# Mamba-2 layer: RMSNorm, input projection, chunked scan, gated output projection, final norm

A Trainium2 kernel in Tile, and a series of changes to it. Each change is traced through the code, then its result is given.

The kernel splits float32 operands into high and low F32R parts and forms the `wi` and output projections from three matmuls per K tile. An opening loop projects B and C of group 0, then a loop over the other 78 projection tiles runs 16 steps each, and a table `ev` of steps places the decay, state and gating work of the 32 units between the matmuls. PE and SP follow the code order through `MANUAL`, while scalar and vector work is ordered by the scheduler, and all semaphores come from tracked tile accesses. Gated outputs go to DRAM in `yscr`, their squares are summed in `sx`, and an output loop over seven blocks and a final pass over the eighth accumulate into four `acc` tiles. Weights stream through `raw`, `hi` and `lo` slots, and the row factor `ry`, the residual `x` and the final norm are applied on the way out.

## The inputs

The reference program's inputs, by name, type and shape:

~~~text
x: float32 [1, 512, 2048]
ln_g: float32 [1, 2048]
final_g: float32 [2048]
ssm_w_in: float32 [1, 2048, 10304]
ssm_conv_w: float32 [1, 4, 6144]
ssm_conv_b: float32 [1, 6144]
ssm_dt_bias: float32 [1, 64]
ssm_a_log: float32 [1, 64]
ssm_d: float32 [1, 64]
ssm_norm_g: float32 [1, 4096]
ssm_w_out: float32 [1, 4096, 2048]
pool_w_in: float32 [0, 2048, 8192]
pool_w_group: float32 [0, 4, 1024, 1024]
pool_scale: float32 [0, 4096]
pool_w_out: float32 [0, 4096, 2048]
~~~

## The kernel

This version passes the check below.

~~~python
from contextlib import ExitStack
import numpy as np
import concourse.bass as bass
import concourse.tile as tile
from concourse import mybir
from concourse._compat import with_exitstack
from concourse.masks import make_identity
F32 = mybir.dt.float32
F32R = mybir.dt.float32r
AF = mybir.ActivationFunctionType
ALU = mybir.AluOpType
MANUAL = {mybir.EngineType.PE, mybir.EngineType.SP}
P = 128
L = 512
DM = 2048
KT = DM // P
DI = 4096
G = 8
H = 64
HD = 64
NC = L // P
UPG = 4
NU = G * UPG
EPS = 1e-6
@with_exitstack
def mamba_layer(ctx: ExitStack, tc: tile.TileContext, d: dict, out: bass.AP):
    nc = tc.nc
    V, S, T, Q = nc.vector, nc.scalar, nc.tensor, nc.gpsimd
    sl = slice(None)
    ctx.enter_context(tc.manual_schedule(engines=MANUAL))
    const = ctx.enter_context(tc.tile_pool(name="const", bufs=1))
    wp = ctx.enter_context(tc.tile_pool(name="wp", bufs=3))
    yp0 = ctx.enter_context(tc.tile_pool(name="yp0", bufs=2))
    dram = ctx.enter_context(tc.tile_pool(name="dram", bufs=1, space=bass.MemoryType.DRAM))
    def psum(name, bufs):
        return tc.tile_pool(name=name, bufs=bufs, space=bass.MemoryType.PSUM)
    ps_mm = ctx.enter_context(psum("ps_mm", 2))
    ph1 = ExitStack()
    sp = ph1.enter_context(tc.tile_pool(name="ssd", bufs=1))
    phx = ExitStack()
    xp = phx.enter_context(tc.tile_pool(name="xhat", bufs=1, side="right"))
    ps_tr = ph1.enter_context(psum("ps_tr", 2))
    ps_yd = ph1.enter_context(psum("ps_yd", 1))
    ps_yo = ph1.enter_context(psum("ps_yo", 1))
    ps_st = ph1.enter_context(psum("ps_st", 1))
    lng = const.tile([P, KT], F32, name="lng")
    S.dma_start(lng, d["lng"])
    one = const.tile([P, 1], F32, name="one")
    V.memset(one, 1.0)
    S.activation(one, one, AF.Identity)
    par = const.tile([P, 48 * 5 + 2 * NU], F32, name="par")
    convw = par[:, 0:192].rearrange("p (t k) -> p t k", k=4)
    convb = par[:, 192:240]
    dskip = par[:, 240:240 + NU]
    ng = par[:, 240 + NU:240 + 2 * NU]
    dab = const.tile([P, 2 * H], F32, name="dab")
    dtb, expa = dab[:, 0:H], dab[:, H:2 * H]
    def load_piece(src, shape, parts=1):
        raw = wp.tile(shape, F32, name="raw", bufs=2)
        n = shape[1] // parts
        for i in range(parts):
            nc.sync.dma_start(raw[:, i * n:(i + 1) * n, :], src[:, i * n:(i + 1) * n, :])
        return raw
    def split_piece(raw, shape, parts=1, pool=None):
        pool = pool or wp
        hi = pool.tile(shape, F32R, name="hi")
        lo = pool.tile(shape, F32R, name="lo")
        n = shape[1] // parts
        for i in range(parts):
            c = slice(i * n, (i + 1) * n)
            S.copy(out=hi[:, c, :], in_=raw[:, c, :])
            V.tensor_tensor(out=lo[:, c, :], in0=raw[:, c, :], in1=hi[:, c, :], op=ALU.subtract)
        return hi, lo
    def rsqrt_small(dst, ssq, pool, n, width, tag, bufs=1):
        v = pool.tile([P, width], F32, name=f"{tag}_v", bufs=bufs)
        V.tensor_scalar(out=v, in0=ssq, scalar1=1.0 / n, scalar2=EPS, op0=ALU.mult, op1=ALU.add)
        r = pool.tile([P, width], F32, name=f"{tag}_r", bufs=bufs)
        S.activation(r, v, AF.Sqrt)
        V.reciprocal(r, r)
        t = pool.tile([P, width], F32, name=f"{tag}_t", bufs=bufs)
        V.tensor_tensor(out=t, in0=r, in1=r, op=ALU.mult)
        V.tensor_tensor(out=t, in0=t, in1=v, op=ALU.mult)
        V.tensor_scalar(out=t, in0=t, scalar1=-0.5, scalar2=1.5, op0=ALU.mult, op1=ALU.add)
        V.tensor_tensor(out=dst, in0=r, in1=t, op=ALU.mult)
    yscr = [dram.tile([P, UPG, L], F32, name=f"yscr{g}") for g in range(G)]
    cscr = dram.tile([H, L], F32, name="cscr")
    escr = dram.tile([H, 2 * P], F32, name="escr")
    seq = [("B", 0), ("C", 0)]
    for u in range(NU):
        if u % UPG == UPG - 1 and u + 1 < NU:
            seq += [("B", (u + 1) // UPG), ("C", (u + 1) // UPG)]
        seq += [("x", u), ("z", u)]
    tile_of = {"z": 0, "x": 32, "B": 64, "C": 72}
    at = {s: i for i, s in enumerate(seq)}
    WSH = [P, 8, P]
    OSH = [P, 2, L]
    NP = 2 * len(seq)
    pieces = {}
    def w_src(n):
        kind, i = seq[n // 2]
        return d["wi"][tile_of[kind] + i, :, (n % 2) * 8:(n % 2) * 8 + 8, :]
    def get_piece(n):
        if n in pieces:
            return
        if n < NP:
            pieces[n] = split_piece(load_piece(w_src(n), WSH), WSH)
        else:
            kb, s, k2 = (n - NP) // 8, (n - NP) // 2 % 4, n % 2
            if kb < G - 1:
                pieces[n] = split_piece(load_piece(d["wo"][kb, s, :, 2 * k2:2 * k2 + 2, :], OSH), OSH, 1,
                                        op if n % 4 == 3 else wp)
    xh = [xp.tile([P, L], F32R, name=f"xh{k}") for k in range(KT)]
    xl = [xp.tile([P, L], F32R, name=f"xl{k}") for k in range(KT)]
    xr2 = [sp.tile([P, L + 3], F32, name=f"xr{i}") for i in range(2)]
    xbuf = [("csb", 2, 0), ("csb", 2, 0), ("m", 1, 0), ("msh", 1, 0), ("msl", 1, 0)]
    def load_x(k2):
        name, bufs, _ = xbuf[k2 % 5]
        raw = sp.tile([P, 2, L], F32, name=name, bufs=bufs)
        n = 2 if k2 else 1
        for j in range(0, 2, n):
            nc.sync.dma_start(raw[:, j:j + n, :], d["xT"][:, 2 * k2 + j:2 * k2 + j + n, :])
        return raw
    def split_x(k2, raw):
        for j in range(2):
            k = 2 * k2 + j
            S.activation(xh[k], raw[:, j, :], AF.Identity, scale=lng[:, k:k + 1])
            V.scalar_tensor_tensor(out=xl[k], in0=raw[:, j, :], scalar=lng[:, k:k + 1],
                                   in1=xh[k].bitcast(F32), op0=ALU.mult, op1=ALU.subtract)
    sx = const.tile([P, L], F32, name="sx")
    sqs = []
    sqbuf = [(n, 2) for n in ("xs", "bc", "y", "z", "csth", "cstl") for _ in range(2)] + \
        [(n, 1) for n in ("xd", "xdth", "xdtl", "bsh")]
    def square_x(k2, raw):
        for j in range(2):
            name, bufs = sqbuf[2 * k2 + j]
            sq = sp.tile([P, L], F32, name=name, bufs=bufs)
            S.activation(sq, raw[:, j, :], AF.Square)
            sqs.append(sq)
    def add_x(k):
        if k == 0:
            V.tensor_tensor(out=sx, in0=sqs[0], in1=sqs[1], op=ALU.add)
        elif k > 1:
            V.tensor_tensor(out=sx, in0=sx, in1=sqs[k], op=ALU.add)
    def mm_k(ps, w, k8, k):
        hi, lo = w
        T.matmul(ps, hi[:, k8, :], xh[k], start=k == 0, stop=False)
        T.matmul(ps, hi[:, k8, :], xl[k], start=False, stop=False)
        T.matmul(ps, lo[:, k8, :], xh[k], start=False, stop=k == KT - 1)
    ps_bc = ps_yd.tile([P, 2, L], F32, name="yd")
    w0, raws, xraw = {}, {}, {}
    def bc_raw(t, half):
        raws[t, half] = wp.tile(WSH, F32, name="raw", bufs=2)
        pool, a, b = (yp0, "yh", "yl") if t and half else (wp, "hi", "lo")
        w0[t, half] = (pool.tile(WSH, F32R, name=a), pool.tile(WSH, F32R, name=b))
    def bc_load(t, half, c):
        nc.sync.dma_start(raws[t, half][:, c, :], w_src(2 * t + half)[:, c, :])
    def bc_split(t, half, c):
        raw, (hi, lo) = raws[t, half], w0[t, half]
        S.copy(out=hi[:, c, :], in_=raw[:, c, :])
        V.tensor_tensor(out=lo[:, c, :], in0=raw[:, c, :], in1=hi[:, c, :], op=ALU.subtract)
    q0, q1 = slice(0, 4), slice(4, 8)
    for t in range(2):
        bc_raw(t, 0)
    bc_load(0, 0, q0)
    xraw[0] = load_x(0)
    bc_load(1, 0, q0)
    xraw[1] = load_x(1)
    bc_load(0, 0, q1)
    bc_load(1, 0, q1)
    xraw[2] = load_x(2)
    for k in range(KT):
        if k == 0:
            bc_split(0, 0, q0)
            split_x(0, xraw[0])
            bc_split(1, 0, q0)
        elif k % 2 == 0:
            split_x(k // 2, xraw[k // 2])
        if k % 2 == 0:
            square_x(k // 2, xraw.pop(k // 2))
        if k == 2:
            for t in range(2):
                bc_split(t, 0, q1)
            xraw[3] = load_x(3)
        if k == 4:
            for t in range(2):
                bc_raw(t, 1)
                bc_load(t, 1, sl)
                if t == 0:
                    xraw[4] = load_x(4)
            xraw[5] = load_x(5)
        if k == 6:
            for t in range(2):
                bc_split(t, 1, q0)
            xraw[6] = load_x(6)
            xraw[7] = load_x(7)
        if k == 8:
            for t in range(2):
                bc_split(t, 1, q1)
        if k == 10:
            nc.sync.dma_start(par, d["par"])
            get_piece(4)
            nc.sync.dma_start(dab, d["dab"].partition_broadcast(P))
        if k == 12:
            get_piece(5)
        for t in range(2):
            mm_k(ps_bc[:, t, :], w0[t, k // 8], k % 8, k)
    ident = const.tile([P, P], F32, name="ident")
    make_identity(nc, ident)
    mask = const.tile([P, 3, P], F32, name="mask")
    Q.memset(mask, 1.0)
    for i in (0, 2):
        Q.affine_select(out=mask[:, i, :], in_=mask[:, i, :], compare_op=ALU.is_ge, fill=0.0, base=0,
                        pattern=[[1, P]], channel_multiplier=-1)
    tri = mask[:, 0, :]
    ones = const.tile([P, P], F32, name="ones")
    Q.memset(ones, 1.0)
    for x in xr2:
        Q.memset(x[:, 0:3], 0.0)
    rtok = const.tile([P, NC], F32, name="rtok")
    rbc = const.tile([P, L], F32, name="rbc")
    def x_norm():
        pssq = ps_tr.tile([P, L], F32, name="tr")
        for c in range(NC):
            T.matmul(pssq[:, c:c + 1], sx[:, c * P:(c + 1) * P], ones[:, 0:1], start=True, stop=True)
        rsqrt_small(rtok, pssq[:, 0:NC], const, DM, NC, "rx")
        diag = sp.tile([P, NC, P], F32, name="z", bufs=2)
        for c in range(NC):
            V.tensor_scalar(out=diag[:, c, :], in0=ident, scalar1=rtok[:, c:c + 1], scalar2=None, op0=ALU.mult)
        def rest():
            prb = ps_tr.tile([P, L], F32, name="tr")
            for c in range(NC):
                T.matmul(prb[:, c * P:(c + 1) * P], ones, diag[:, c, :], start=True, stop=True)
            V.tensor_copy(out=rbc, in_=prb)
        return rest
    dt = const.tile([P, NC, H], F32, name="dt")
    cs = const.tile([P, NC, H], F32, name="cs")
    wl = const.tile([P, NC, H], F32, name="wl")
    win = const.tile([P, 2, H], F32, name="win")
    dts = {}
    def dt_load():
        wd = load_piece(d["wdt"], [P, KT, HD])
        wa = [sp.tile([P, KT // 2, P], F32R, name=n) for n in ("msh", "msl")]
        for i in range(2):
            c = slice(i * 8, i * 8 + 8)
            S.copy(out=wa[i][:, :, 0:H], in_=wd[:, c, :])
            V.tensor_tensor(out=wa[i][:, :, H:P], in0=wd[:, c, :], in1=wa[i][:, :, 0:H], op=ALU.subtract)
        dts["w"] = wa
    def dt_mm():
        ps = ps_tr.tile([P, L], F32, name="tr")
        for k in range(KT):
            w = dts["w"][k // 8][:, k % 8, :]
            T.matmul(ps, w, xh[k], start=k == 0, stop=False)
            T.matmul(ps, w, xl[k], start=False, stop=k == KT - 1)
        dr = sp.tile([P, L], F32, name="y", bufs=2)
        V.tensor_tensor(out=dr, in0=ps, in1=rbc, op=ALU.mult)
        dts["r"] = dr
    def dt_softplus():
        pt = ps_tr.tile([P, NC, P], F32, name="tr")
        for c in range(NC):
            T.transpose(pt[:, c, :], dts["r"][:, c * P:(c + 1) * P], ident)
        t0 = sp.tile([P, NC, H], F32, name="z", bufs=2)
        t1 = sp.tile([P, NC, H], F32, name="y", bufs=2)
        t2 = sp.tile([P, NC, H], F32, name="z", bufs=2)
        V.tensor_tensor(out=t0, in0=pt[:, :, 0:H], in1=dtb.unsqueeze(1).to_broadcast([P, NC, H]), op=ALU.add)
        V.tensor_tensor(out=t0, in0=pt[:, :, H:P], in1=t0, op=ALU.add)
        V.scalar_tensor_tensor(out=t1, in0=t0, scalar=-1.0, in1=t0, op0=ALU.mult, op1=ALU.max)
        S.activation(t1, t1, AF.Exp, scale=-1.0)
        V.tensor_scalar(out=t2, in0=t1, scalar1=2.0, scalar2=None, op0=ALU.add)
        V.reciprocal(t2, t2)
        V.tensor_tensor(out=t1, in0=t1, in1=t2, op=ALU.mult)
        V.tensor_tensor(out=t2, in0=t1, in1=t1, op=ALU.mult)
        q = sp.tile([P, NC, H], F32, name="y", bufs=2)
        V.tensor_scalar(out=q, in0=t2, scalar1=1.0 / 17, scalar2=None, op0=ALU.mult)
        for n in (15, 13, 11, 9, 7, 5, 3):
            V.scalar_tensor_tensor(out=q, in0=q, scalar=1.0 / n, in1=t2, op0=ALU.add, op1=ALU.mult)
        V.scalar_tensor_tensor(out=q, in0=q, scalar=1.0, in1=t1, op0=ALU.add, op1=ALU.mult)
        V.tensor_scalar(out=t0, in0=t0, scalar1=0.0, scalar2=None, op0=ALU.max)
        V.scalar_tensor_tensor(out=dt, in0=q, scalar=2.0, in1=t0, op0=ALU.mult, op1=ALU.add)
        S.activation(expa, expa, AF.Exp)
        V.scalar_tensor_tensor(out=t1, in0=dt, scalar=-1.0, in1=expa.unsqueeze(1).to_broadcast([P, NC, H]),
                               op0=ALU.mult, op1=ALU.mult)
        dts["a"] = t1
    def dt_sums():
        pc = ps_tr.tile([P, NC, H], F32, name="tr")
        T.matmul(pc, tri, dts["a"], start=True, stop=True)
        V.tensor_copy(out=cs, in_=pc)
        pl = ps_tr.tile([P, NC, H], F32, name="tr")
        T.matmul(pl, ones, dts["a"], start=True, stop=True)
        V.tensor_tensor(out=wl, in0=pl, in1=cs, op=ALU.subtract)
        V.tensor_tensor(out=win[:, 0, :], in0=pl[:, 1, :], in1=wl[:, 0, :], op=ALU.add)
        V.tensor_copy(out=win[:, 1, :], in_=wl[:, 1, :])
        S.activation(win, win, AF.Exp)
    def dt_spread():
        pct = ps_tr.tile([H, NC, P], F32, name="tr")
        for c in range(NC):
            T.transpose(pct[:, c, :], cs[:, c, :], ident)
        cst = sp.tile([H, NC, P], F32, name="xd")
        V.tensor_copy(out=cst, in_=pct)
        nc.sync.dma_start(cscr, cst.rearrange("h c l -> h (c l)"))
        ec = sp.tile([H, 2, P], F32, name="y", bufs=2)
        S.activation(ec[:, 0, :], cst[:, 2, :], AF.Exp)
        S.activation(ec[:, 1, :], cst[:, 3, :], AF.Exp, bias=cst[:, 2, P - 1:P])
        nc.sync.dma_start(escr, ec.rearrange("h c l -> h (c l)"))
    nconv = [0]
    def conv_silu(ps, t, name, bufs):
        xr = xr2[nconv[0] % 2]
        nconv[0] += 1
        V.tensor_tensor(out=xr[:, 3:L + 3], in0=ps, in1=rbc, op=ALU.mult)
        ca = sp.tile([P, L], F32, name=name, bufs=bufs)
        V.tensor_scalar(out=ca, in0=xr[:, 3:L + 3], scalar1=convw[:, t, 3:4], scalar2=convb[:, t:t + 1],
                        op0=ALU.mult, op1=ALU.add)
        for k in range(3):
            V.scalar_tensor_tensor(out=ca, in0=xr[:, k:k + L], scalar=convw[:, t, k:k + 1], in1=ca,
                                   op0=ALU.mult, op1=ALU.add)
        S.activation(ca, ca, AF.Silu)
        return ca
    def split(src, shape, name, bufs=1):
        hi = sp.tile(shape, F32R, name=name + "h", bufs=bufs)
        lo = sp.tile(shape, F32R, name=name + "l", bufs=bufs)
        S.copy(out=hi, in_=src)
        V.tensor_tensor(out=lo, in0=src, in1=hi, op=ALU.subtract)
        return hi, lo
    def mm3(o, a, b, sa, sb):
        T.matmul(o, a[0][sa], b[0][sb], start=True, stop=False)
        T.matmul(o, a[0][sa], b[1][sb], start=False, stop=False)
        T.matmul(o, a[1][sa], b[0][sb], start=False, stop=True)
    gr = [dict() for _ in range(G)]
    un = [dict() for _ in range(NU)]
    def g_b(g, ps):
        gr[g]["Bs"] = conv_silu(ps, 32 + g, "bc", 2)
        gr[g]["B"] = split(gr[g]["Bs"], [P, L], "bs")
    def g_bt(g):
        pbt = ps_tr.tile([P, 2, P], F32, name="tr")
        for c in range(2):
            T.transpose(pbt[:, c, :], gr[g]["Bs"][:, c * P:(c + 1) * P], ident)
        gr[g]["Bt"] = split(pbt, [P, 2, P], "bt", 2)
    def g_c(g, ps):
        gr[g]["C"] = split(conv_silu(ps, 40 + g, "bc", 2), [P, L], "cst", 2)
    def g_cb(g):
        cbm = sp.tile([P, 2, 3, P], F32, name="cbm")
        for i in range(2):
            pcb = ps_tr.tile([P, 3, P], F32, name="tr")
            s0 = slice(i * 2 * P, i * 2 * P + P)
            s1 = slice(i * 2 * P + P, (i + 1) * 2 * P)
            l2 = slice(i * 2 * P, (i + 1) * 2 * P)
            mm3(pcb[:, 0:2, :], gr[g]["B"], gr[g]["C"], (sl, s0), (sl, l2))
            mm3(pcb[:, 2, :], gr[g]["B"], gr[g]["C"], (sl, s1), (sl, s1))
            V.tensor_tensor(out=cbm[:, i], in0=pcb, in1=mask, op=ALU.mult)
        gr[g]["cbm"] = cbm
    def u_load(u):
        csb = sp.tile([P, 2, L], F32, name="csb", bufs=2)
        nc.sync.dma_start(csb, cscr[2 * u:2 * u + 2, :].partition_broadcast(P))
        ecs = sp.tile([P, 2 * P], F32, name="ecs", bufs=3)
        for hh in range(2):
            nc.sync.dma_start(ecs[hh * HD:hh * HD + HD, :], escr[2 * u + hh, :].partition_broadcast(HD))
        un[u]["csb"], un[u]["ecs"] = csb, ecs
    def u_decay(u):
        csb, h0, cbm = un[u]["csb"], 2 * u, gr[u // UPG]["cbm"]
        m = sp.tile([P, 2, 6 * P], F32, name="m")
        ma = m[:, :, 0:4 * P].rearrange("p c (h l) -> p c h l", h=2)
        mb = m[:, :, 4 * P:6 * P].rearrange("p c (h l) -> p c h l", h=2)
        for i in range(2):
            for hh in range(2):
                h = h0 + hh
                la = csb[:, hh, i * 2 * P:i * 2 * P + P]
                lb = csb[:, hh, i * 2 * P + P:(i + 1) * 2 * P]
                V.tensor_scalar(out=ma[:, i, hh, 0:P], in0=la, scalar1=cs[:, 2 * i, h:h + 1], scalar2=0.0,
                                op0=ALU.subtract, op1=ALU.min)
                V.tensor_scalar(out=ma[:, i, hh, P:2 * P], in0=lb, scalar1=wl[:, 2 * i, h:h + 1], scalar2=0.0,
                                op0=ALU.add, op1=ALU.min)
                V.tensor_scalar(out=mb[:, i, hh, :], in0=lb, scalar1=cs[:, 2 * i + 1, h:h + 1], scalar2=0.0,
                                op0=ALU.subtract, op1=ALU.min)
        S.activation(m, m, AF.Exp)
        for i in range(2):
            V.tensor_tensor(out=ma[:, i], in0=ma[:, i], op=ALU.mult,
                            in1=cbm[:, i, 0:2, :].rearrange("p b l -> p (b l)").unsqueeze(1).to_broadcast([P, 2, 2 * P]))
            V.tensor_tensor(out=mb[:, i], in0=mb[:, i], op=ALU.mult,
                            in1=cbm[:, i, 2, :].unsqueeze(1).to_broadcast([P, 2, P]))
        un[u]["ms"] = split(m, [P, 2, 6 * P], "ms")
    def u_x(u, ps):
        un[u]["xs"] = conv_silu(ps, u, "xs", 2)
    def u_xt(u):
        xs, h0 = un[u]["xs"], 2 * u
        pt = ps_tr.tile([P, NC, 2, HD], F32, name="tr")
        for c in range(NC):
            T.transpose(pt[:, c], xs[:, c * P:(c + 1) * P], ident)
        xd = sp.tile([P, NC, 2, HD], F32, name="xd")
        V.tensor_tensor(out=xd, in0=pt, in1=dt[:, :, h0:h0 + 2].unsqueeze(3).to_broadcast([P, NC, 2, HD]),
                        op=ALU.mult)
        xw = sp.tile([P, 2, 2, HD], F32, name="xw")
        V.tensor_tensor(out=xw, in0=xd[:, 0:2],
                        in1=win[:, :, h0:h0 + 2].unsqueeze(3).to_broadcast([P, 2, 2, HD]), op=ALU.mult)
        un[u]["xws"] = split(xw, [P, 2, 2, HD], "xws")
        un[u]["xdt"] = split(xd, [P, NC, 2, HD], "xdt")
    def u_state(u):
        pst = ps_st.tile([P, 2 * HD], F32, name="st")
        Bt, xw = gr[u // UPG]["Bt"], un[u]["xws"]
        terms = [(Bt[0], xw[0]), (Bt[0], xw[1]), (Bt[1], xw[0])]
        for c in range(2):
            for i, (a, b) in enumerate(terms):
                T.matmul(pst, a[:, c, :], b[:, c].rearrange("p h d -> p (h d)"), start=c + i == 0, stop=c + i == 3)
        un[u]["sts"] = split(pst, [P, 2 * HD], "sts")
    def u_yd(u, i):
        if i == 0:
            un[u]["pyd"] = ps_yd.tile([P, 2, 2, 2 * P], F32, name="yd")
        pyd, xs = un[u]["pyd"], un[u]["xs"]
        x, m = un[u]["xdt"], un[u]["ms"]
        terms = [(x[0], m[0]), (x[0], m[1]), (x[1], m[0])]
        for j, (a, b) in enumerate(terms):
            T.matmul(pyd[:, i].rearrange("p h l -> p (h l)"), a[:, 2 * i].rearrange("p h d -> p (h d)"),
                     b[:, i, 0:4 * P], start=j == 0, stop=False)
        for j, (a, b) in enumerate(terms):
            T.matmul(pyd[:, i, :, P:2 * P], a[:, 2 * i + 1].rearrange("p h d -> p (h d)"),
                     b[:, i, 4 * P:6 * P].rearrange("p (h l) -> p h l", h=2), start=False, stop=j == 2)
        if i == 1:
            y = sp.tile([P, L], F32, name="y", bufs=2)
            for hh in range(2):
                r = slice(hh * HD, hh * HD + HD)
                V.scalar_tensor_tensor(out=y[r].rearrange("p (c l) -> p c l", c=2),
                                       in0=xs[r].rearrange("p (c l) -> p c l", c=2),
                                       scalar=dskip[r, u:u + 1], in1=pyd[r, :, hh, :],
                                       op0=ALU.mult, op1=ALU.add)
            un[u]["y"] = y
    def u_z(u, ps):
        z = sp.tile([P, L], F32, name="z", bufs=2)
        V.tensor_tensor(out=z, in0=ps, in1=rbc, op=ALU.mult)
        S.activation(z, z, AF.Silu)
        un[u]["z"] = z
    def u_yo(u):
        y, ecs = un[u]["y"], un[u]["ecs"]
        pyo = ps_yo.tile([P, 2 * P], F32, name="yo")
        mm3(pyo, un[u]["sts"], gr[u // UPG]["C"], (sl,), (sl, slice(2 * P, L)))
        V.tensor_tensor(out=ecs, in0=pyo, in1=ecs, op=ALU.mult)
        V.tensor_tensor(out=y[:, 2 * P:L], in0=y[:, 2 * P:L], in1=ecs, op=ALU.add)
        V.tensor_tensor(out=y, in0=y, in1=un[u]["z"], op=ALU.mult)
        nc.sync.dma_start(yscr[u // UPG][:, u % UPG, :], y)
        sq = un[u]["z"]
        if u == 0:
            S.activation(sx, y, AF.Square)
        else:
            S.activation(sq, y, AF.Square)
            V.tensor_tensor(out=sx, in0=sx, in1=sq, op=ALU.add)
    ev = {}
    def add(step, f, *a):
        ev.setdefault(step, []).append((f, a))
    for g in range(G):
        b = at["B", g] * KT
        if g:
            add(b + (25 if g > 1 else 30), g_bt, g)
            add(b + 52, g_cb, g)
    for u in range(NU):
        b = at["x", u] * KT
        w = [-14, 7, 27, 34, 36, 37, 43]
        if u < 4:
            w = [[57, 62, 54, 68, 78, 79, 82], [26, 50, 49, 58, 74, 75, 78], [2, 44, 45, 52, 62, 63, 66], [-14, 7, 29, 36, 37, 38, 45]][u]
        for o, f in zip(w, (u_load, u_decay, u_xt, u_state, lambda u: u_yd(u, 0), lambda u: u_yd(u, 1), u_yo)):
            add(b + o, f, u)
    def run(step):
        for f, a in ev.pop(step, ()):
            f(*a)
    def finish(n, ps):
        kind, i = seq[n]
        {"B": g_b, "C": g_c, "x": u_x, "z": u_z}[kind](i, ps)
    def load_y(kb, pool):
        yh, yl = [], []
        for k2 in range(2):
            yr = pool.tile([P, 2, L], F32, name="yr", bufs=1)
            nc.sync.dma_start(yr, yscr[kb][:, 2 * k2:2 * k2 + 2, :])
            h = pool.tile([P, 2, L], F32R, name="yh", bufs=2)
            lo = pool.tile([P, 2, L], F32R, name="yl", bufs=2)
            for j in range(2):
                kk = kb * 4 + k2 * 2 + j
                S.activation(h[:, j, :], yr[:, j, :], AF.Identity, scale=ng[:, kk:kk + 1])
                V.scalar_tensor_tensor(out=lo[:, j, :], in0=yr[:, j, :], scalar=ng[:, kk:kk + 1],
                                       in1=h[:, j, :].bitcast(F32), op0=ALU.mult, op1=ALU.subtract)
                yh.append(h[:, j, :])
                yl.append(lo[:, j, :])
        return yh, yl
    ys = {}
    def first_y():
        ys[0] = load_y(0, yp0)
    add(len(seq) * KT - 56, first_y)
    b0 = 2 * KT
    st = {}
    def norm_a():
        st["rest"] = x_norm()
    def norm_b():
        st["rest"]()
        finish(0, ps_bc[:, 0, :])
        finish(1, ps_bc[:, 1, :])
        finish(2, st["x0"])
    for k in range(KT):
        add(b0 + k // 2, add_x, k)
    add(b0 + 3, dt_load)
    add(b0 + 10, norm_a)
    add(b0 + 16, norm_b)
    add(b0 + 16, dt_mm)
    add(b0 + 30, g_bt, 0)
    add(b0 + 26, dt_softplus)
    add(b0 + 37, g_cb, 0)
    add(b0 + 53, dt_sums)
    add(b0 + 56, dt_spread)
    for n in range(2, len(seq)):
        ps = None
        for k in range(KT):
            if k % 8 == 0:
                get_piece(2 * n + k // 8 + 2)
            run(n * KT + k)
            if ps is None:
                ps = ps_mm.tile([P, L], F32, name="mm")
            mm_k(ps, pieces[2 * n + k // 8], k % 8, k)
            if k % 8 == 7:
                del pieces[2 * n + k // 8]
        if n == 2:
            st["x0"] = ps
        else:
            finish(n, ps)
    phx.close()
    assert NP + 3 not in pieces
    op = ctx.enter_context(tc.tile_pool(name="op", bufs=1, side="right"))
    acc = [op.tile([P, DM], F32, name=f"acc{t}") for t in range(NC)]
    step = len(seq) * KT
    def mm_o(ps, y, w, t):
        tt = slice(t * P, (t + 1) * P)
        for k in range(4):
            hi, lo = w[k // 2]
            hi, lo = hi[:, k % 2, :], lo[:, k % 2, :]
            T.matmul(ps, y[0][k][:, tt], hi, start=k == 0, stop=False)
            T.matmul(ps, y[0][k][:, tt], lo, start=False, stop=False)
            T.matmul(ps, y[1][k][:, tt], hi, start=False, stop=k == 3)
    def y_norm():
        pssq = ps_tr.tile([P, L], F32, name="tr")
        for c in range(NC):
            T.matmul(pssq[:, c:c + 1], sx[:, c * P:(c + 1) * P], ones[:, 0:1], start=True, stop=True)
        rsqrt_small(ry, pssq[:, 0:NC], const, DI, NC, "ry")
    ry = const.tile([P, NC], F32, name="ry")
    ps_o = ps_mm
    add(max(ev) + 8, y_norm)
    wlast = []
    def last_piece(i):
        s, k2 = i // 2, i % 2
        raw = load_piece(d["wo"][G - 1, s, :, 2 * k2:2 * k2 + 2, :], OSH)
        hi = fp.tile(OSH, F32R, name=f"hi{i}") if i < 7 else op.tile(OSH, F32R, name="hi")
        lo = fp.tile(OSH, F32R, name=f"lo{i}") if i < 7 else op.tile(OSH, F32R, name="lo")
        S.copy(out=hi, in_=raw)
        V.tensor_tensor(out=lo, in0=raw, in1=hi, op=ALU.subtract)
        wlast.append((hi, lo))
    for kb in range(G - 1):
        for s in range(4):
            n0 = NP + (kb * 4 + s) * 2
            for t in range(NC):
                if t % 2 == 0:
                    get_piece(n0 + 2 + t // 2)
                if kb > 2 and s % 2 and t == 1 and len(wlast) < 7:
                    last_piece(len(wlast))
                if s == 1 and t == 0:
                    ys[kb + 1] = load_y(kb + 1, yp0 if kb % 2 else op)
                for k in range(4):
                    run(step)
                    step += 1
                c = slice(s * L, (s + 1) * L)
                a = acc[t][:, c]
                if kb == 1 + t:
                    xt = fp.tile([P, L], F32, name="xt", bufs=3)
                    nc.sync.dma_start(xt, d["x"][t * P:(t + 1) * P, c])
                    V.scalar_tensor_tensor(out=a, in0=a, scalar=ry[:, t:t + 1], in1=xt, op0=ALU.mult, op1=ALU.add)
                ps = ps_o.tile([P, L], F32, name="mm")
                mm_o(ps, ys[kb], (pieces[n0], pieces[n0 + 1]), t)
                if kb == 0:
                    S.copy(out=a, in_=ps)
                elif kb <= t:
                    V.tensor_tensor(out=a, in0=ps, in1=a, op=ALU.add)
                else:
                    V.scalar_tensor_tensor(out=a, in0=ps, scalar=ry[:, t:t + 1], in1=a, op0=ALU.mult, op1=ALU.add)
            del pieces[n0], pieces[n0 + 1]
        if kb == 0:
            assert not ev
            ph1.close()
            ps_o = ctx.enter_context(psum("ps_o", 6))
            fp = ctx.enter_context(tc.tile_pool(name="fp", bufs=1))
            fg = fp.tile([P, DM], F32, name="fg")
            nc.sync.dma_start(fg, d["fg"].partition_broadcast(P))
    kb = G - 1
    last_piece(7)
    for t in range(NC):
        ss = fp.tile([P, 4], F32, name="ss", bufs=2)
        xg = acc[t - 1] if t else fp.tile([P, DM], F32, name="xg")
        for s in range(4):
            ps = ps_o.tile([P, L], F32, name="mm")
            mm_o(ps, ys[kb], wlast[2 * s:2 * s + 2], t)
            a = acc[t][:, s * L:(s + 1) * L]
            V.scalar_tensor_tensor(out=a, in0=ps, scalar=ry[:, t:t + 1], in1=a, op0=ALU.mult, op1=ALU.add)
            sq = fp.tile([P, L], F32, name="sq", bufs=2)
            S.activation(sq, a, AF.Square, accum_out=ss[:, s:s + 1])
            V.tensor_tensor(out=xg[:, s * L:(s + 1) * L], in0=a, in1=fg[:, s * L:(s + 1) * L], op=ALU.mult)
        s1 = fp.tile([P, 1], F32, name="s1", bufs=2)
        V.tensor_reduce(out=s1, in_=ss, axis=mybir.AxisListType.X, op=ALU.add)
        ro = fp.tile([P, 1], F32, name="ro", bufs=2)
        rsqrt_small(ro, s1, fp, DM, 1, "ro", 2)
        n = 2 if t < NC - 1 else 4
        for i in range(n):
            c = slice(i * (DM // n), (i + 1) * (DM // n))
            if i < n - 1:
                V.tensor_scalar(out=xg[:, c], in0=xg[:, c], scalar1=ro, scalar2=None, op0=ALU.mult)
            else:
                S.activation(xg[:, c], xg[:, c], AF.Identity, scale=ro)
            (nc.sync, nc.scalar)[i // (n - 1)].dma_start(out[t * P:(t + 1) * P, c], xg[:, c])
def layout(x, ln_g, final_g, w_in, conv_w, conv_b, dt_bias, a_log, dsk, norm_g, w_out):
    c = np.ascontiguousarray
    w = w_in[0]
    return {
        "x": c(x[0]),
        "xT": c(x[0].T.reshape(KT, P, L).transpose(1, 0, 2)),
        "lng": c(ln_g[0].reshape(KT, P).T),
        "fg": c(final_g),
        "wi": c(w[:, :10240].reshape(KT, P, 80, P).transpose(2, 1, 0, 3)),
        "wdt": c(w[:, 10240:].reshape(KT, P, H).transpose(1, 0, 2)),
        "par": c(np.concatenate([conv_w[0].reshape(4, 48, P).transpose(2, 1, 0).reshape(P, 192),
                                 conv_b[0].reshape(48, P).T, np.repeat(dsk[0], HD).reshape(NU, P).T,
                                 norm_g[0].reshape(NU, P).T], axis=1)),
        "dab": c(np.concatenate([dt_bias[0], a_log[0]])),
        "wo": c(w_out[0].reshape(G, 4, P, 4, L).transpose(0, 3, 2, 1, 4)),
    }
def kernel(x, ln_g, final_g, ssm_w_in, ssm_conv_w, ssm_conv_b, ssm_dt_bias, ssm_a_log, ssm_d,
           ssm_norm_g, ssm_w_out, **unused):
    import concourse.bacc as bacc
    from concourse.bass_utils import run_bass_kernel_spmd
    arrays = layout(*[np.asarray(a) for a in (x, ln_g, final_g, ssm_w_in, ssm_conv_w, ssm_conv_b,
                                              ssm_dt_bias, ssm_a_log, ssm_d, ssm_norm_g, ssm_w_out)])
    nc = bacc.Bacc("TRN2", target_bir_lowering=False, num_devices=1)
    d = {n: nc.dram_tensor(f"in_{n}", a.shape, mybir.dt.from_np(a.dtype), kind="ExternalInput").ap()
         for n, a in arrays.items()}
    out = nc.dram_tensor("out", (L, DM), F32, kind="ExternalOutput").ap()
    with tile.TileContext(nc) as tc:
        mamba_layer(tc, d, out)
    r = run_bass_kernel_spmd(nc, [{f"in_{n}": a for n, a in arrays.items()}], core_ids=[0])
    return r.results[0]["out"].reshape(1, L, DM)
~~~

## The check

Each version is built for the chip and then run in the instruction-level simulator with its race detector on. The run must end, and the outputs must be finite and agree with the reference within bounds. A version can fail by a data race (a PSUM bank conflict among them), a semaphore race, a deadlock, NaN or inf, wrong values, a read of memory that it has not written, or a refusal by the build. The simulator fills memory that was never written with NaN and refuses most reads of bytes that still belong to an earlier tile. Tile gives a tile its slot at its first write; tiles of one tag take their slots in the order in which the code first writes them, while other ready work may be reordered; a deadlock over slots is found when the kernel is built.

## Change 1, to the kernel above

~~~diff
--- before.py
+++ after.py
@@ -551,8 +551,8 @@
             for t in range(NC):
                 if t % 2 == 0:
                     get_piece(n0 + 2 + t // 2)
-                if kb > 2 and s % 2 and t == 1 and len(wlast) < 7:
-                    last_piece(len(wlast))
+                if kb > 2 and s % 2 and t == 1:
+                    last_piece(2 * (kb - 3) + s // 2)
                 if s == 1 and t == 0:
                     ys[kb + 1] = load_y(kb + 1, yp0 if kb % 2 else op)
                 for k in range(4):
@@ -581,7 +581,6 @@
             fg = fp.tile([P, DM], F32, name="fg")
             nc.sync.dma_start(fg, d["fg"].partition_broadcast(P))
     kb = G - 1
-    last_piece(7)
     for t in range(NC):
         ss = fp.tile([P, 4], F32, name="ss", bufs=2)
         xg = acc[t - 1] if t else fp.tile([P, DM], F32, name="xg")
~~~

The change loads all eight last-block output-weight pieces inside the kb loop, computing each index from kb and s, and drops the later call to last_piece(7). Two things are to be checked: whether the op slots "hi" and "lo" for piece 7 are released by work that does not itself wait for that piece, and whether the computed indices fill wlast with pieces 0 to 7 in order.

`op` is built with `bufs=1`, so its tags "hi" and "lo" have one slot each, used by pieces with `n % 4 == 3`. At kb = 6, s = 3, `n0` is 160 + 54 = 214, and piece 215 holds both slots when `last_piece(7)` is reached at t = 1. The readers still to come are the `mm_o` calls of t = 1 to 3. They need pieces 214 and 215, `ys[6]` and `ps_o` tiles. `ps_o` has six slots, and those three calls reuse slots last filled at s = 1, t = 3 up to s = 2, t = 1, whose vector evacuations are written earlier. `get_piece` of 216 and 217 gives block 7 and loads nothing. So no reader of piece 215 needs the copy of piece 7, and the slots are released.

The call runs once per odd s, at t = 1, for kb = 3 to 6. The expression `2 * (kb - 3) + s // 2` gives 0 and 1, then 2 and 3, 4 and 5, 6 and 7. `wlast.append` keeps that order, so `wlast[2 * s:2 * s + 2]` takes the two halves of column slice s, and all eight exist before the final pass.

Verdict: it passes the check.

Result: the version passed the check.

## Change 2, to the kernel above

~~~diff
--- before.py
+++ after.py
@@ -446,15 +446,33 @@
     for g in range(G):
         b = at["B", g] * KT
         if g:
-            add(b + (25 if g > 1 else 30), g_bt, g)
+            add(b + 25, g_bt, g)
             add(b + 52, g_cb, g)
     for u in range(NU):
         b = at["x", u] * KT
-        w = [-14, 7, 27, 34, 36, 37, 43]
-        if u < 4:
-            w = [[57, 62, 54, 68, 78, 79, 82], [26, 50, 49, 58, 74, 75, 78], [2, 44, 45, 52, 62, 63, 66], [-14, 7, 29, 36, 37, 38, 45]][u]
-        for o, f in zip(w, (u_load, u_decay, u_xt, u_state, lambda u: u_yd(u, 0), lambda u: u_yd(u, 1), u_yo)):
-            add(b + o, f, u)
+        if u > 1:
+            add(b - 14, u_load, u)
+            add(b + (5 if u > 2 else 14), u_decay, u)
+            add(b + 25, u_xt, u)
+            add(b + 33, u_state, u)
+            add(b + 34, u_yd, u, 0)
+            add(b + 36, u_yd, u, 1)
+            add(b + 42, u_yo, u)
+        elif u == 1:
+            add(b + 13, u_load, u)
+            add(b + 25, u_xt, u)
+            add(b + 31, u_decay, u)
+            add(b + 33, u_state, u)
+            add(b + 44, u_yd, u, 0)
+            add(b + 45, u_yd, u, 1)
+            add(b + 48, u_yo, u)
+        else:
+            add(b + 45, u_xt, u)
+            add(b + 52, u_decay, u)
+            add(b + 53, u_state, u)
+            add(b + 61, u_yd, u, 0)
+            add(b + 62, u_yd, u, 1)
+            add(b + 66, u_yo, u)
     def run(step):
         for f, a in ev.pop(step, ()):
             f(*a)
@@ -479,7 +497,7 @@
     ys = {}
     def first_y():
         ys[0] = load_y(0, yp0)
-    add(len(seq) * KT - 56, first_y)
+    add(len(seq) * KT - 60, first_y)
     b0 = 2 * KT
     st = {}
     def norm_a():
@@ -488,18 +506,16 @@
         st["rest"]()
         finish(0, ps_bc[:, 0, :])
         finish(1, ps_bc[:, 1, :])
-        finish(2, st["x0"])
-    for k in range(KT):
-        add(b0 + k // 2, add_x, k)
     add(b0 + 3, dt_load)
-    add(b0 + 10, norm_a)
-    add(b0 + 16, norm_b)
+    add(b0 + 5, norm_a)
+    add(b0 + 14, norm_b)
     add(b0 + 16, dt_mm)
-    add(b0 + 30, g_bt, 0)
-    add(b0 + 26, dt_softplus)
-    add(b0 + 37, g_cb, 0)
-    add(b0 + 53, dt_sums)
-    add(b0 + 56, dt_spread)
+    add(b0 + 17, g_bt, 0)
+    add(b0 + 20, dt_softplus)
+    add(b0 + 24, g_cb, 0)
+    add(b0 + 42, dt_sums)
+    add(b0 + 44, dt_spread)
+    add(b0 + 44, u_load, 0)
     for n in range(2, len(seq)):
         ps = None
         for k in range(KT):
@@ -511,12 +527,8 @@
             mm_k(ps, pieces[2 * n + k // 8], k % 8, k)
             if k % 8 == 7:
                 del pieces[2 * n + k // 8]
-        if n == 2:
-            st["x0"] = ps
-        else:
-            finish(n, ps)
+        finish(n, ps)
     phx.close()
-    assert NP + 3 not in pieces
     op = ctx.enter_context(tc.tile_pool(name="op", bufs=1, side="right"))
     acc = [op.tile([P, DM], F32, name=f"acc{t}") for t in range(NC)]
     step = len(seq) * KT
~~~

The change rewrites the event steps for the units and the opening phase, removes the add_x events and the deferred finish(2, st["x0"]), and moves first_y. Two things are to be checked: whether the csb slot wanted by u_load(2) is freed by work not queued behind that load on SP, and whether sx holds the sum of all sixteen squares when x_norm reads it.

"csb" has two slots. `u_load` runs for unit 0 at step 32 + 44 = 76, for unit 1 at 64 + 13 = 77 and for unit 2 at 96 − 14 = 82. The third load waits on SP for the tile of unit 0, read by the vector instructions of `u_decay(0)` at step 84. Those need the load of unit 0, which is ahead on SP, `cs` and `wl` from `dt_sums` at 74, and the "m" slot last used by `xraw[7]`. Nothing there comes from SP work after step 82, so this place holds.

`square_x` writes sixteen squares into the tiles of `sqs`. Only `add_x` sums them into `sx`, and the loop with `add(b0 + k // 2, add_x, k)` was its only caller. With that loop gone, the first writer of `sx` is `S.activation(sx, y, AF.Square)` in `u_yo(0)`, at step 32 + 66 = 98. `norm_a` runs at 32 + 5 = 37, and `x_norm` feeds `sx[:, c * P:(c + 1) * P]` to its matmuls. The first of them reads bytes that no instruction has written.

Verdict: it reads memory that it has not written, or goes out of bounds.

Result: the version read memory that it had not written, or went out of bounds.

~~~text
RuntimeError: Attempt to read data for sbuf tensor sx_140 (id: 44) accessed memory that's uninitialized
~~~

## Change 3, to the kernel above

~~~diff
--- before.py
+++ after.py
@@ -223,7 +223,7 @@
         for c in range(NC):
             T.matmul(pssq[:, c:c + 1], sx[:, c * P:(c + 1) * P], ones[:, 0:1], start=True, stop=True)
         rsqrt_small(rtok, pssq[:, 0:NC], const, DM, NC, "rx")
-        diag = sp.tile([P, NC, P], F32, name="z", bufs=2)
+        diag = sp.tile([P, NC, P], F32, name="xs", bufs=2)
         for c in range(NC):
             V.tensor_scalar(out=diag[:, c, :], in0=ident, scalar1=rtok[:, c:c + 1], scalar2=None, op0=ALU.mult)
         def rest():
@@ -251,7 +251,7 @@
             w = dts["w"][k // 8][:, k % 8, :]
             T.matmul(ps, w, xh[k], start=k == 0, stop=False)
             T.matmul(ps, w, xl[k], start=False, stop=k == KT - 1)
-        dr = sp.tile([P, L], F32, name="y", bufs=2)
+        dr = sp.tile([P, L], F32, name="xs", bufs=2)
         V.tensor_tensor(out=dr, in0=ps, in1=rbc, op=ALU.mult)
         dts["r"] = dr
     def dt_softplus():
~~~

The change allocates diag in x_norm and dr in dt_mm under the tag "xs" instead of "z" and "y". Two things are to be checked: whether an "xs" slot is free for dr while the first u_x result holds the other, and whether the reads of dr in dt_softplus can finish without waiting for a later "xs" tile.

"xs" has two slots of 2048 bytes per partition, and `diag`, `dr` and a convolution result each take exactly 2048. The tag is first written by `sqs[0]` and `sqs[1]`, then `diag` at step 42, the result of `u_x(0)` and `dr`, both at step 48. `add_x` with k = 0 reads both squares at step 32, so `diag` and the result of `u_x(0)` take their two slots. `dr` then needs the slot of `diag`, whose last readers are the four matmuls into `prb` in `rest()`. They need `ones`, `diag` and a "tr" slot, and `dr` itself is a product with `rbc`, the copy of `prb`. Its slot is therefore released by work that `dr` already depends on.

The reads of `dr` are four transposes into `pt` at step 32 + 26 = 58. They need `ident` and the "tr" slot of `prb`, which the copy into `rbc` frees. The next "xs" tile is written by `u_x(1)`, after step 79, from matmuls that PE issues later than those transposes. That tile waits for `dr`, and `dr` waits for nothing of it.

Verdict: it passes the check.

Result: the version passed the check.

## Change 4, to the kernel above

~~~diff
--- before.py
+++ after.py
@@ -107,8 +107,7 @@
         else:
             kb, s, k2 = (n - NP) // 8, (n - NP) // 2 % 4, n % 2
             if kb < G - 1:
-                pieces[n] = split_piece(load_piece(d["wo"][kb, s, :, 2 * k2:2 * k2 + 2, :], OSH), OSH, 1,
-                                        op if n % 4 == 3 else wp)
+                pieces[n] = split_piece(load_piece(d["wo"][kb, s, :, 2 * k2:2 * k2 + 2, :], OSH), OSH)
     xh = [xp.tile([P, L], F32R, name=f"xh{k}") for k in range(KT)]
     xl = [xp.tile([P, L], F32R, name=f"xl{k}") for k in range(KT)]
     xr2 = [sp.tile([P, L + 3], F32, name=f"xr{i}") for i in range(2)]
~~~

The change takes every prefetched output-weight piece's hi and lo from wp, where every fourth one came from op. Two things are to be checked: whether piece n0+3 can wait for a wp slot held by n0 without blocking the matmuls that release it, and whether the raw slots and SP loads queued behind that piece still let those matmuls proceed.

`wp` gives "hi" and "lo" three slots each. During one s, pieces `n0` and `n0 + 1` are in use, `n0 + 2` is split at t = 0 into the third slot, and `n0 + 3` is asked for at t = 2. Its split waits until the `mm_o` calls of t = 2 and t = 3 have read `n0`. Those calls need only pieces `n0` and `n0 + 1`, `ys[kb]` and an accumulator. At kb = 0 `ps_mm` has two slots, and t = 2 and t = 3 reuse those of t = 0 and t = 1, whose `S.copy(out=a, in_=ps)` is written before the split at t = 2. Later blocks have six slots in `ps_o`. At kb = 0 the event matmuls still ahead of them on PE, such as those of `u_yo(31)` at t = 2 of s = 0, read no weight piece. No matmul of this s reads `n0 + 3`, so the wait ends.

"raw" has two slots. The load of `n0 + 3` reuses the slot of `n0 + 1`, or of `n0 + 2` where `last_piece` took one between. Both of those splits have a weight slot without this pass's remaining matmuls. SP therefore moves past the load, and the `xt` and `load_y` transfers behind it proceed.

Verdict: it passes the check.

Result: the version passed the check.

## Change 5, on top of change 1

~~~diff
--- before.py
+++ after.py
@@ -61,10 +61,9 @@
         for i in range(parts):
             nc.sync.dma_start(raw[:, i * n:(i + 1) * n, :], src[:, i * n:(i + 1) * n, :])
         return raw
-    def split_piece(raw, shape, parts=1, pool=None):
-        pool = pool or wp
-        hi = pool.tile(shape, F32R, name="hi")
-        lo = pool.tile(shape, F32R, name="lo")
+    def split_piece(raw, shape, parts=1):
+        hi = wp.tile(shape, F32R, name="hi")
+        lo = wp.tile(shape, F32R, name="lo")
         n = shape[1] // parts
         for i in range(parts):
             c = slice(i * n, (i + 1) * n)
@@ -107,8 +106,7 @@
         else:
             kb, s, k2 = (n - NP) // 8, (n - NP) // 2 % 4, n % 2
             if kb < G - 1:
-                pieces[n] = split_piece(load_piece(d["wo"][kb, s, :, 2 * k2:2 * k2 + 2, :], OSH), OSH, 1,
-                                        op if n % 4 == 3 else wp)
+                pieces[n] = split_piece(load_piece(d["wo"][kb, s, :, 2 * k2:2 * k2 + 2, :], OSH), OSH)
     xh = [xp.tile([P, L], F32R, name=f"xh{k}") for k in range(KT)]
     xl = [xp.tile([P, L], F32R, name=f"xl{k}") for k in range(KT)]
     xr2 = [sp.tile([P, L + 3], F32, name=f"xr{i}") for i in range(2)]
@@ -150,8 +148,7 @@
     w0, raws, xraw = {}, {}, {}
     def bc_raw(t, half):
         raws[t, half] = wp.tile(WSH, F32, name="raw", bufs=2)
-        pool, a, b = (yp0, "yh", "yl") if t and half else (wp, "hi", "lo")
-        w0[t, half] = (pool.tile(WSH, F32R, name=a), pool.tile(WSH, F32R, name=b))
+        w0[t, half] = (wp.tile(WSH, F32R, name="hi"), wp.tile(WSH, F32R, name="lo"))
     def bc_load(t, half, c):
         nc.sync.dma_start(raws[t, half][:, c, :], w_src(2 * t + half)[:, c, :])
     def bc_split(t, half, c):
@@ -294,7 +291,7 @@
         pct = ps_tr.tile([H, NC, P], F32, name="tr")
         for c in range(NC):
             T.transpose(pct[:, c, :], cs[:, c, :], ident)
-        cst = sp.tile([H, NC, P], F32, name="xd")
+        cst = sp.tile([H, NC, P], F32, name="z", bufs=2)
         V.tensor_copy(out=cst, in_=pct)
         nc.sync.dma_start(cscr, cst.rearrange("h c l -> h (c l)"))
         ec = sp.tile([H, 2, P], F32, name="y", bufs=2)
@@ -434,7 +431,7 @@
         V.tensor_tensor(out=y[:, 2 * P:L], in0=y[:, 2 * P:L], in1=ecs, op=ALU.add)
         V.tensor_tensor(out=y, in0=y, in1=un[u]["z"], op=ALU.mult)
         nc.sync.dma_start(yscr[u // UPG][:, u % UPG, :], y)
-        sq = un[u]["z"]
+        sq = sp.tile([P, L], F32, name="z", bufs=2)
         if u == 0:
             S.activation(sx, y, AF.Square)
         else:
@@ -452,7 +449,7 @@
         b = at["x", u] * KT
         w = [-14, 7, 27, 34, 36, 37, 43]
         if u < 4:
-            w = [[57, 62, 54, 68, 78, 79, 82], [26, 50, 49, 58, 74, 75, 78], [2, 44, 45, 52, 62, 63, 66], [-14, 7, 29, 36, 37, 38, 45]][u]
+            w = [[57, 62, 54, 70, 78, 79, 82], [26, 50, 36, 50, 74, 75, 78], [2, 44, 40, 50, 62, 63, 66], [-14, 7, 29, 37, 39, 40, 46]][u]
         for o, f in zip(w, (u_load, u_decay, u_xt, u_state, lambda u: u_yd(u, 0), lambda u: u_yd(u, 1), u_yo)):
             add(b + o, f, u)
     def run(step):
@@ -516,7 +513,6 @@
         else:
             finish(n, ps)
     phx.close()
-    assert NP + 3 not in pieces
     op = ctx.enter_context(tc.tile_pool(name="op", bufs=1, side="right"))
     acc = [op.tile([P, DM], F32, name=f"acc{t}") for t in range(NC)]
     step = len(seq) * KT
@@ -540,8 +536,8 @@
     def last_piece(i):
         s, k2 = i // 2, i % 2
         raw = load_piece(d["wo"][G - 1, s, :, 2 * k2:2 * k2 + 2, :], OSH)
-        hi = fp.tile(OSH, F32R, name=f"hi{i}") if i < 7 else op.tile(OSH, F32R, name="hi")
-        lo = fp.tile(OSH, F32R, name=f"lo{i}") if i < 7 else op.tile(OSH, F32R, name="lo")
+        hi = fp.tile(OSH, F32R, name=f"hi{i}")
+        lo = fp.tile(OSH, F32R, name=f"lo{i}")
         S.copy(out=hi, in_=raw)
         V.tensor_tensor(out=lo, in0=raw, in1=hi, op=ALU.subtract)
         wlast.append((hi, lo))
@@ -568,8 +564,6 @@
                 mm_o(ps, ys[kb], (pieces[n0], pieces[n0 + 1]), t)
                 if kb == 0:
                     S.copy(out=a, in_=ps)
-                elif kb <= t:
-                    V.tensor_tensor(out=a, in0=ps, in1=a, op=ALU.add)
                 else:
                     V.scalar_tensor_tensor(out=a, in0=ps, scalar=ry[:, t:t + 1], in1=a, op0=ALU.mult, op1=ALU.add)
             del pieces[n0], pieces[n0 + 1]
~~~

The change moves weight pieces and w0[1, 1] into wp, gives last_piece its own fp tiles, retags cst and sq as "z", shifts unit events, and drops the kb <= t branch. Two things are to be checked: whether four w0 halves can pass through three wp slots without a circular wait, and whether each block's contribution to acc is scaled by ry exactly once.

`w0[0, 0]`, `w0[1, 0]` and `w0[0, 1]` fill the three "hi" and "lo" slots of `wp`. The split of `w0[1, 1]` at k = 6 waits for `w0[0, 0]`, last read by the matmuls of k = 7. Those need `xh[6]`, `xh[7]` and their low parts, written by `split_x(3)` ahead of that split, from a load queued at k = 2. Piece 5, asked for at k = 12, waits for `w0[0, 1]` until k = 15. That step needs `split_x(7)`, written later in the code, but scalar and vector work is outside `MANUAL`, its tiles are its own, and it may pass the waiting copy. No circle forms.

At kb = 0 `acc[t]` takes an unscaled copy. At kb = 1 + t, `a` is multiplied by `ry` and `xt` is added. Every kb from 1 on now adds `ps` times `ry`. For t = 0 the multiplication comes first, so each block is scaled once. For t = 1, block 1 enters already scaled and is multiplied by `ry` again at kb = 2. For t = 2 this befalls blocks 1 and 2, for t = 3 blocks 1 to 3. Output rows 128 to 511 carry `ry` squared in those terms.

Verdict: it gives wrong values.

Result: the version gave wrong values.

~~~text
output 0 (1, 512, 2048): relative error 1.805e-01 (under 2e-2 is asked for); farthest at (0, 167, 983): 1.0027341842651367 for -0.5234033465385437
~~~

## Change 6, to the kernel above

~~~diff
--- before.py
+++ after.py
@@ -488,18 +488,16 @@
         st["rest"]()
         finish(0, ps_bc[:, 0, :])
         finish(1, ps_bc[:, 1, :])
-        finish(2, st["x0"])
-    for k in range(KT):
-        add(b0 + k // 2, add_x, k)
     add(b0 + 3, dt_load)
-    add(b0 + 10, norm_a)
-    add(b0 + 16, norm_b)
+    add(b0 + 5, norm_a)
+    add(b0 + 14, norm_b)
     add(b0 + 16, dt_mm)
-    add(b0 + 30, g_bt, 0)
-    add(b0 + 26, dt_softplus)
-    add(b0 + 37, g_cb, 0)
-    add(b0 + 53, dt_sums)
-    add(b0 + 56, dt_spread)
+    add(b0 + 17, g_bt, 0)
+    add(b0 + 20, dt_softplus)
+    add(b0 + 24, g_cb, 0)
+    add(b0 + 42, dt_sums)
+    add(b0 + 44, dt_spread)
+    add(b0 + 44, u_load, 0)
     for n in range(2, len(seq)):
         ps = None
         for k in range(KT):
@@ -511,12 +509,8 @@
             mm_k(ps, pieces[2 * n + k // 8], k % 8, k)
             if k % 8 == 7:
                 del pieces[2 * n + k // 8]
-        if n == 2:
-            st["x0"] = ps
-        else:
-            finish(n, ps)
+        finish(n, ps)
     phx.close()
-    assert NP + 3 not in pieces
     op = ctx.enter_context(tc.tile_pool(name="op", bufs=1, side="right"))
     acc = [op.tile([P, DM], F32, name=f"acc{t}") for t in range(NC)]
     step = len(seq) * KT
~~~

The change moves most of the opening events earlier, removes the add_x events, adds u_load(0) at b0 + 44 beside the unit loop's own, and finishes n == 2 directly. Two things are to be checked: whether sx holds the complete sum of squares before x_norm multiplies it by ones, and whether both u_load(0) calls obtain csb and ecs slots without stalling SP on work behind them.

The opening loop leaves sixteen squares in the tiles of `sqs`; `square_x` does not touch `sx`. The sum is made by `add_x`, whose k = 0 call is the first write of `sx`. The diff deletes `add(b0 + k // 2, add_x, k)` and no other line calls that function. The next writer is `S.activation(sx, y, AF.Square)` in `u_yo(0)`, at step 32 + 82 = 114. `norm_a` now runs at 32 + 5 = 37, where `x_norm` passes `sx[:, c * P:(c + 1) * P]` to a matmul against `ones[:, 0:1]`. PE reads `sx` before anything has filled it, and `rtok` and `rbc` would be built from those bytes.

`u_load(0)` runs at step 32 + 44 = 76 and again at 32 + 57 = 89. The first `csb` tile is touched only by its own load, because `un[0]["csb"]` is replaced before `u_decay(0)` at 94. Its slot serves `u_load(1)` at 90, and `u_load(2)` at 98 waits for `u_decay(0)`, whose `csb` load is ahead on SP and whose `cs` and `wl` come from `dt_sums` at 74. `ecs` has three slots, and the fourth load reuses the unread first one. This place holds; the unwritten `sx` decides.

Verdict: it reads memory that it has not written, or goes out of bounds.

Result: the version read memory that it had not written, or went out of bounds.

~~~text
RuntimeError: Attempt to read data for sbuf tensor sx_140 (id: 44) accessed memory that's uninitialized
~~~
